# A change to a kernel

A Trainium2 kernel in raw Bass. Each change is traced through the code before it is run; then its result is given, and at the end why.

## The inputs

From the reference program:

~~~python
D_MODEL = 1024
BATCH = 1
SEQ = 256
DEPTH = 2
NORM_EPS = 1e-6
D_FF = 2816
FFN_RES_SCALE = 0.5
A_HEADS = 8
A_HEAD_DIM = 64
A_PATTERNS = ((128, 1), (512, 4), (2048, 16))
A_BLOCK = 128
B_HEADS = 4
B_HEAD_DIM = 128
B_CONV = 4
B_CHUNK = 64
C_D_INNER = 2 * D_MODEL
C_HEAD_DIM = 64
C_HEADS = C_D_INNER // C_HEAD_DIM
C_GROUPS = 4
C_STATE = 128
C_CONV = 4
C_CHUNK = 64
A_WIDTH = A_HEADS * A_HEAD_DIM
B_WIDTH = B_HEADS * B_HEAD_DIM
EVEN_IN = 3 * A_WIDTH + 4 * B_WIDTH + 2 * B_HEADS
C_XBC = C_D_INNER + 2 * C_GROUPS * C_STATE
ODD_IN = C_D_INNER + C_XBC + C_HEADS
N_EVEN = (DEPTH + 1) // 2
N_ODD = DEPTH // 2
CTX_LEN = 256
GRID_W = 64
N_MIXERS = 3
DA_HEADS = 8
DA_HEAD_DIM = 64
DA_V_DIM = 2 * DA_HEAD_DIM
ROPE_F = DA_HEAD_DIM // 4
ROPE_THETA = 10000.0
Q_BLOCK = 128
FN_GROUPS = 8
FN_GROUP_DIM = D_MODEL // FN_GROUPS
HY_ORDER = 2
HY_EMB = 33
HY_BANDS = (HY_EMB - 1) // 2
HY_FILTER_HIDDEN = 64
HY_SIN_FREQ = 1.0
HY_FAST_DECAY = 0.3
HY_SLOW_DECAY = 1.5
TOP_K = 2
def setup_inputs(seed=0):
    out = dict(first_inputs(seed))
    for name, value in second_inputs(seed + 1).items():
        if name != "x":
            out[name + "_2"] = value
    return out
def setup_inputs(seed=0):
    import zlib
    import numpy as np
    out = dict(_drawn_inputs(seed))
    spreads = {}
    factors = {'odd_conv_b': 3.726,
     'ada_b_2': 2.765,
     'norm1_g_2': 8.0,
     'norm2_g_2': 7.253,
     'attn_lq1_2': 64.0,
     'attn_lk1_2': 64.0,
     'attn_lq2_2': 5.387,
     'attn_lk2_2': 4.903,
     'attn_subln_g_2': 8.0,
     'fnet_b_o_2': 59.048,
     'final_g_2': 8.131}
    for name, (base, spread) in spreads.items():
        noise = np.random.default_rng([zlib.crc32(name.encode()), seed]).standard_normal(out[name].shape)
        drawn = base * np.exp(spread * noise) if base else spread * noise
        out[name] = jnp.asarray(drawn.astype(out[name].dtype))
    for name, factor in factors.items():
        out[name] = (out[name] * factor).astype(out[name].dtype)
    return out
~~~

## The kernel

This version passes the check below. Parts that the changes do not touch are left out, as marked.

~~~python
from contextlib import ExitStack
import concourse.bass as bass
from concourse import mybir
F32 = mybir.dt.float32
F32R = mybir.dt.float32r
I32 = mybir.dt.int32
U32 = mybir.dt.uint32
ALU = mybir.AluOpType
ACT = mybir.ActivationFunctionType
AX_X = mybir.AxisListType.X
P = 128
TOKENS = 256
TB = TOKENS // P
DM = 1024
DC = DM // P
BANK = 512
# ... lines 17 to 95 left out
    for tb in range(TB):
# ... lines 97 to 103 left out
    for tb in range(TB):
# ... lines 105 to 112 left out
    for tb in range(TB):
# ... lines 114 to 119 left out
def build_block_kernel(nc, t, const, out):
    ctx = ExitStack()
    with ctx:
# ... lines 123 to 180 left out
        h_ready = sem("h_ready")
# ... lines 182 to 300 left out
        mo_link = sem("mo_link")
# ... lines 302 to 313 left out
        mo_end_y = sem("mo_end_y")
        mo_end_c = sem("mo_end_c")
# ... lines 316 to 405 left out
        y_first = scr[:, 0:2048].rearrange("p (b n) -> p b n", b=TB)
# ... lines 407 to 544 left out
        def _(pool):
# ... lines 546 to 625 left out
            pool.wait_ge(h_ready, n(h_ready))
            pool.dma_start(f_g, const[:, C_DFTG:C_DFTG + 384].rearrange("p (k n) -> p k n", k=3)).then_inc(tab_in, 16)
            pool.dma_start(f_l, const[:, C_DFTL:C_DFTL + 512].rearrange("p (b n) -> p b n", b=TB)).then_inc(tab_in, 16)
            for k in range(2):
                c = slice(4 * k, 4 * k + 4)
# ... lines 631 to 676 left out
            for k, dst in enumerate((y_first, y_second)):
# ... lines 678 to 682 left out
            for tb in range(TB):
                pool.tensor_scalar(y_first[:, tb, :], y_first[:, tb, :], p_gate[:, tb:tb + 1], None, ALU.mult).then_inc(mo_base, 1)
# ... lines 685 to 707 left out
        def _(act):
# ... lines 709 to 806 left out
            def y_high(tb, base, bank, scale, shift):
                t = slice(tb * P, (tb + 1) * P)
# ... lines 809 to 831 left out
            def to_dense():
# ... lines 833 to 837 left out
                half_root(1, h_ready)
# ... lines 839 to 887 left out
            def even():
# ... lines 889 to 920 left out
                def exps(i):
                    act.wait_ge(at_mx, n(at_mx))
                    for tb, k in ((0, slice(0, P)), (1, slice(P, 3 * P))):
# ... lines 924 to 1261 left out
            def fourier():
# ... lines 1263 to 1266 left out
                half_root(1, h_ready)
# ... lines 1268 to 1276 left out
            def experts():
# ... lines 1278 to 1286 left out
                half_root(1, h_ready)
# ... lines 1288 to 1314 left out
                for tb in range(TB):
                    half_root(tb, h_ready)
# ... lines 1317 to 1338 left out
        def _(dve):
# ... lines 1340 to 1378 left out
            def lo_ahead(k):
                lo(k)
                gp[0] -= k
                ahead[0] = k
# ... lines 1383 to 1410 left out
            def y_low(tb, base):
                t = slice(tb * P, (tb + 1) * P)
# ... lines 1413 to 1426 left out
            def add_post(tb, factor):
                dve.wait_ge(bt_done, n(bt_done))
                link(dve.reciprocal(rstd[:, tb:tb + 1], rt[:, tb:tb + 1]))
                for k in range(2):
                    cols = slice(k * BANK, (k + 1) * BANK)
                    dve.scalar_tensor_tensor(xn[:, tb, cols], ps[:, 2 * tb + k, :], rstd[:, tb:tb + 1], wbc[:, cols],
                                             ALU.mult, ALU.mult).then_inc(dve_link, 1)
                for k in range(2):
                    cols = slice(k * BANK, (k + 1) * BANK)
                    dve.wait_ge(dve_link, n(dve_link))
                    dve.scalar_tensor_tensor(h[:, tb, cols], xn[:, tb, cols], factor, h[:, tb, cols],
# ... lines 1438 to 1463 left out
            def gated(ff, tbs=TB, beside=None, scaled=False, sums=None, windows=None, row=False, led=False):
# ... lines 1465 to 1472 left out
                for i, (_, width) in enumerate(s):
# ... lines 1474 to 1485 left out
                    elif not row:
                        lo_ahead(2)
                    dve.wait_ge(silu_done, n(silu_done))
                    dve.wait_ge(gran_used, n.gran(up_end))
                    if scaled:
                        for tb in range(tbs):
                            at = slice(tb * BANK, tb * BANK + width)
# ... lines 1493 to 1556 left out
            def to_dense():
# ... lines 1558 to 1567 left out
                add_half(1, 0).then_inc(h_ready, 1)
# ... lines 1569 to 1578 left out
            def even():
# ... lines 1580 to 1703 left out
                for T in range(TB):
# ... lines 1705 to 1707 left out
                    for i in range(B_HEADS):
                        at = slice(i * P, (i + 1) * P)
# ... lines 1710 to 1712 left out
                for T in range(TB):
                    lo(2)
                    dve.wait_ge(ahi_done, n(ahi_done))
                    at = slice(T * P, (T + 1) * P)
# ... lines 1717 to 1721 left out
            def odd():
# ... lines 1723 to 1739 left out
                def weighted_x(g):
                    cols = slice(g * BANK, (g + 1) * BANK)
                    dve.wait_ge(o_tc, n(o_tc))
                    link(dve.tensor_tensor(eight(o_xdt[:, 0, :]), eight(o_x[:, 0, cols]), bc(of(T_DT, 0, g), C_DIM), ALU.mult))
                    dve.tensor_tensor(eight(o_xd), eight(o_xdt[:, 0, :]), bc(of(T_EDEC, 0, g), C_DIM), ALU.mult)
                    dve.tensor_tensor(eight(o_xdt[:, 1, :]), eight(o_x[:, 1, cols]), bc(of(T_DT, 1, g), C_DIM), ALU.mult).then_inc(og_x, 1)
# ... lines 1746 to 1759 left out
                def gate(g, T):
                    cols = slice(g * BANK, (g + 1) * BANK)
                    x = o_x[:, T, cols]
# ... lines 1763 to 1768 left out
                    dve.tensor_tensor(o_z[:, T, cols], o_z[:, T, cols], x, ALU.mult).then_inc(og_yz, 1)
# ... lines 1770 to 1862 left out
                for T in range(TB):
                    lo(2)
                    dve.wait_ge(og_hi, n(og_hi))
                    for i in range(4):
                        at = slice(T * P, (T + 1) * P)
# ... lines 1868 to 1888 left out
            def add_half(tb, bank, half=None):
                cols = slice(0, DM) if half is None else slice(BANK * half, BANK * half + BANK)
                link(dve.tensor_tensor(xn[:, tb, cols], banks(bank + 2 * tb, 2)[:, cols], wbc[:, cols], ALU.mult))
                return dve.tensor_tensor(h[:, tb, cols], h[:, tb, cols], xn[:, tb, cols], ALU.add)
# ... lines 1893 to 1895 left out
            def diff_attention():
# ... lines 1897 to 1934 left out
                lo_ahead(2)
                maxima(0)
                maxima(1)
                lo_ahead(3)
# ... lines 1939 to 1953 left out
            def fourier():
# ... lines 1955 to 1967 left out
                add_half(1, 0).then_inc(h_ready, 1)
# ... lines 1969 to 1993 left out
            def experts():
                end = gp[0]
                dve.wait_ge(br_done, BR_FNET)
                add_half(0, 4).then_inc(h_first, 1)
                link(dve.tensor_reduce(r_b, ps[:, 2, 0:64].rearrange("p (c e) -> p e c", c=DC), AX_X, ALU.add))
                lo_ahead(2)
                dve.wait_ge(gran_used, end)
                add_half(1, 4, 0).then_inc(h_first, 1)
                add_half(1, 4, 1).then_inc(h_ready, 1)
                half_rstd(0).then_inc(ro_dve, 1)
                for k in range(2):
                    dve.wait_ge(ro_pe, 2 + k)
                    dve.tensor_copy(xt[:, DM + BANK * k:DM + BANK * k + BANK], ps[:, 2 + k, :]).then_inc(ro_dve, 1)
                half_rstd(1).then_inc(ro_dve, 1)
                dve.wait_ge(ro_dve, 4)
                dve.wait_ge(mo_lg, n(mo_lg))
                for tb in range(TB):
                    ins = dve.scalar_tensor_tensor(r_lg[:, tb, :], ps[:, 0, 8 * tb:8 * tb + 8], rstd[:, tb:tb + 1], r_b, ALU.mult, ALU.add)
                link(ins)
                def best(value, oh):
                    link(dve.tensor_reduce(value, r_lg, AX_X, ALU.max))
                    link(dve.tensor_tensor(r_tmp, r_lg, bc(value, 8), ALU.is_ge))
                    link(dve.tensor_tensor(r_tmp, r_tmp, bc_mid(r_rev, TB), ALU.mult))
                    link(dve.tensor_reduce(r_g1, r_tmp, AX_X, ALU.max))
                    link(dve.tensor_tensor(oh, bc_mid(r_rev, TB), bc(r_g1, 8), ALU.is_equal))
                best(r_v1, r_oh1)
                link(dve.scalar_tensor_tensor(r_lg, r_oh1, NEG, r_lg, ALU.mult, ALU.add))
                best(r_v2, r_oh2)
                dve.tensor_tensor(r_q[:, R_SEL:R_SEL + 2, :], r_oh1, r_oh2, ALU.add).then_inc(mo_sel, 1)
                dve.tensor_tensor(r_d, r_v2, r_v1, ALU.subtract).then_inc(mo_sel, 1)
                dve.wait_ge(ro_act, 4)
                link(dve.tensor_scalar(r_g1, r_e, 1.0, None, ALU.add))
                link(dve.reciprocal(r_g1, r_g1))
                link(dve.tensor_tensor(r_g2, r_g1, r_e, ALU.mult))
                def gather_half(k):
                    dve.wait_ge(mo_x, n(mo_x))
                    for c in range(4):
                        cols = slice(c * P, (c + 1) * P)
                        ins = dve.tensor_scalar(mo_xe[k][:, cols], ps[:, 5 + 2 * k, cols],
                                                mod(MOD_A2)(4 * k + c), mod(MOD_B2)(4 * k + c), ALU.mult, ALU.add)
                    ins.then_inc(mo_xc, 1)
                def gather_out():
                    gather_half(0)
                    gather_half(1)
                def gathered_low(k):
                    dve.wait_ge(mo_xh, n(mo_xh))
                    dve.tensor_tensor(act_lo[:, 4 * k:4 * k + 4, 0:P], mo_xe[k].rearrange("p (c n) -> p c n", c=4),
                                      act_hi[:, 4 * k:4 * k + 4, 0:P].bitcast(F32), ALU.subtract).then_inc(mo_xl, 1)
                def gathered():
                    gathered_low(0)
                    gathered_low(1)
                dve.wait_ge(mo_lg, n(mo_lg))
                link(dve.tensor_copy(r_q[:, R_RANK:R_RANK + 2, :], ps[:, 0, 16:32].rearrange("p (b e) -> p b e", b=TB)))
                for tb in range(TB):
                    ins = dve.tensor_scalar(mo_P[:, tb, :], iota[:, 0:P], r_q[:, R_RANK + tb, 0:1], r_q[:, R_SEL + tb, 0:1],
                                            ALU.is_equal, ALU.mult)
                ins.then_inc(mo_link, 1)
                link(dve.tensor_scalar(r_cnt, ps[:, 0, 32:40], P + 0.5, None, ALU.is_ge))
                dve.tensor_copy(r_ids[:, 0:8], iota[:, P:P + 8])
                link(dve.tensor_reduce(r_ids[:, 11:12], r_cnt, AX_X, ALU.add))
                dve.tensor_scalar(r_ids[:, 12:13], r_ids[:, 11:12], N_EXPERTS - 1.0, None, ALU.add)
                dve.tensor_scalar(r_ids[:, 11:12], r_ids[:, 11:12], float(N_EXPERTS), None, ALU.add)
                link(dve.tensor_tensor(r_code, r_cnt, r_rev, ALU.mult))
                for k in range(MAX_EXTRA):
                    link(dve.tensor_reduce(r_ck[:, k:k + 1], r_code, AX_X, ALU.max))
                    dve.tensor_scalar(r_ohk[:, k, :], r_rev, r_ck[:, k:k + 1], None, ALU.is_equal)
                    link(dve.scalar_tensor_tensor(r_code, r_code, r_ck[:, k:k + 1], r_code, ALU.is_lt, ALU.mult))
                link(dve.tensor_scalar(r_ids[:, 8:11], r_ck, -1.0, float(N_EXPERTS), ALU.mult, ALU.add))
                link(dve.tensor_scalar(r_ids[:, 8:11], r_ids[:, 8:11], N_EXPERTS - 1.0, None, ALU.min))
                dve.tensor_copy(eid[:], r_ids[0:1, :]).then_inc(mo_ids, 1)
                for k in range(2):
                    gather_half(k)
                    dve.wait_ge(mo_xc, n.last(mo_xc) + k + 1)
                    gathered_low(k)
                dve.wait_ge(mo_ids, 1)
                def fetched(tb):
                    y = y_first[:, tb, :]
                    dve.wait_ge(mo_base, tb + 1)
                    dve.scalar_tensor_tensor(y, y_second[:, tb, :], p_gate[:, 2 + tb:3 + tb], y, ALU.mult, ALU.add).then_inc(mo_link, 1)
                def fetched_scaled(tb):
                    y = y_first[:, tb, :]
                    dve.wait_ge(mo_link, 2 + 2 * tb)
# ... lines 2076 to 2082 stand in the diff
                    if i == FF_STEPS:
                        gathered()
                def moved_and_fetched(i):
                    if i == GATHERED_AT - 1:
                        dve.wait_ge(ro_act, 5)
                        fetched(0)
                    if i == GATHERED_AT:
                        fetched_scaled(0)
                    moved(i)
                    if i == FF_STEPS - 1:
                        fetched_added(0)
# ... lines 2094 to 2100 stand in the diff
                    start_blocks(n, b)
                    gated(FF2, 1, moved)
                    lo_ahead(2)
                    end_blocks(n)
# ... lines 2105 to 2124 stand in the diff
            dve.memset(xt[:, 0:P + BANK], 0.0)
            dve.memset(epsc[:], EPS).then_inc(rows_c, 1)
            dve.wait_ge(rows_t, 1)
            dve.tensor_copy(colv[:, V_NW:V_NW + 96], ps[:, 0, 0:96]).then_inc(rows_c, 1)
            dve.wait_ge(rows_c, 2)
            start(nw(0, 0))
            gated(FF1, scaled=True)
            dve.wait_ge(rows_t, 2)
            dve.tensor_copy(colv[:, 0:ROWS_A], ps[:, 4, 0:ROWS_A])
            dve.tensor_copy(colv[:, P:P + 96], ps[:, 4, P:P + 96])
            dve.tensor_copy(colv[:, V_ADAB:V_ADAB + 96], ps[:, 4, 256:352])
            dve.tensor_copy(identr[:], ident)
            dve.tensor_copy(negr[:], neg)
            dve.tensor_copy(colv[:, V_N1:V_N1 + 32], ps[:, 4, 352:384]).then_inc(rows_c, 1)
            boundary(0.5, nw(0, 2), 0)
            even()
            boundary(1.0, nw(0, 4), 0)
            gated(FF1, scaled=True, sums=0, windows=SUMS_FIRST)
            boundary(0.5, nw(1, 0), 0)
            gated(FF1, scaled=True, sums=0, windows=SUMS_SECOND)
            mod_columns(0)
            at_sum[0], credit[0] = 0, 0
            boundary(0.5, nw(1, 2), 4)
            odd()
            boundary(1.0, nw(1, 4), 0)
            gated(FF1, scaled=True, beside=context, windows=CTX_WINDOWS)
            to_attention(0.5)
            diff_attention()
            to_dense()
            row_diag(modv[:, MOD_G2:MOD_G2 + 8], rowd)
            gated(FF2, sums=1, windows=SUMS_DENSE, row=True, led=True)
            fourier()
            experts()
        @block.tensor
        def _(pe):
            n = Count()
            gp = [0]
            def three(out_ap, chunk, cols, g, o, width, start, stop):
                hi, lo = act_hi[:, chunk, cols], act_lo[:, chunk, cols]
                whi, wlo = w_hi[:, g % SPLITS, o:o + width], w_lo[:, g % SPLITS, o:o + width]
                pe.matmul(out_ap, hi, whi, start=start, stop=False)
                pe.matmul(out_ap, lo, whi, start=False, stop=False)
                return pe.matmul(out_ap, hi, wlo, start=False, stop=stop)
            def up(k, outs, between=None, ready=None):
                last = sum(granule(g // 2, 0)[0] for g in range(gp[0], gp[0] + k))
                chunk = 0
                for g in range(gp[0], gp[0] + k):
                    c, width, _ = granule(g // 2, g % 2)
                    pe.wait_ge(lo_done, n.gran(g + 1))
                    for i in range(c):
                        if ready is not None and chunk % 4 == 0:
                            pe.wait_ge(ready, n(ready))
                        for base, cols, bank in outs:
                            ins = three(ps[:, bank, 0:width], base + chunk, cols, g, i * width, width,
                                        chunk == 0, chunk == last - 1)
                        chunk += 1
                    ins.then_inc(gran_used, 1)
                    if between:
                        between(g - gp[0])
                gp[0] += k
            def h_transposes(tb, half, bank, first=False):
                if not first:
                    pe.wait_ge(hh_done, n(hh_done))
                for i in range(4):
                    c = 4 * half + i
                    ins = pe.transpose(ps[:, bank + i // 2, (i % 2) * P:(i % 2 + 1) * P], h[:, tb, c * P:(c + 1) * P], ident)
                ins.then_inc(ht_done, 1)
            def lead(bank, first=False):
                for tb in range(TB):
                    for k in range(4):
                        g = gp[0] + k
                        c, width, _ = granule(g // 2, g % 2)
                        pe.wait_ge(lo_done, g + 1)
                        pe.wait_ge(nlo_done, n(nlo_done))
                        for i in range(c):
                            ins = three(ps[:, bank + tb, 0:width], 2 * k + i, slice(tb * P, tb * P + P), g, i * width, width,
                                        k == 0 and i == 0, k == 3 and i == 1)
                        if tb:
                            ins.then_inc(gran_used, 1)
                        if tb == 0 and k == 1:
# ... lines 2205 to 2209 left out
            def down(chunks, first=False, final=False, tbs=TB, alo=False, bank=0, ready=None):
                for i, chunk in enumerate(chunks):
# ... lines 2212 to 2217 left out
                    for tb in range(tbs):
                        for nh in range(2):
                            ins = three(ps[:, bank + 2 * tb + nh, :], chunk, slice(tb * P, tb * P + P), g, nh * BANK, BANK,
# ... lines 2221 to 2223 left out
            def tail(chunks, free=None, act_low=None, bank=0, beside=None):
                for tb in range(TB):
                    if act_low:
                        pe.wait_ge(*act_low[tb])
                    for k, chunk in enumerate(chunks):
                        g = gp[0] + k
                        pe.wait_ge(lo_done, g + 1)
                        for nh in range(2):
                            ins = three(ps[:, bank + 2 * tb + nh, :], chunk, slice(tb * P, tb * P + P), g, nh * BANK, BANK, False, k == 3)
# ... lines 2233 to 2247 left out
            def to_attention():
                for k in range(4):
# ... lines 2250 to 2253 left out
                    for i in range(c):
                        for tb in range(TB):
                            three(ps[:, 4 + tb, 0:width], 2 * k + i, slice(tb * P, tb * P + P), g, i * width, width,
# ... lines 2257 to 2264 left out
            def lead_half(tb, base, bank, beside=None):
                for k in range(4):
# ... lines 2267 to 2271 left out
                    for i in range(c):
                        ins = three(ps[:, bank + tb, 0:width], base + 2 * k + i, slice(tb * P, tb * P + P), g, i * width, width,
# ... lines 2274 to 2283 left out
            def gated(ff, tbs=TB, beside=None, scaled=False, closing=None, sums=None, windows=None, row=False, ready=None, led=False):
                s = steps(ff)
                last = len(s) - 1
                blocks = [slice(tb * P, tb * P + P) for tb in range(tbs)]
# ... lines 2288 to 2348 left out
            def even():
                blocks = [slice(tb * P, tb * P + P) for tb in range(TB)]
# ... lines 2351 to 2378 left out
                def scores(i):
                    r, c = slice((i % 2) * A_DIM, (i % 2 + 1) * A_DIM), i // 2
# ... lines 2381 to 2522 left out
            def odd():
                blocks = [slice(tb * P, tb * P + P) for tb in range(TB)]
# ... lines 2525 to 2538 left out
                def c_times_b(g):
                    for T in range(TB):
                        tok = slice(T * P, T * P + P)
# ... lines 2542 to 2577 left out
                def half_down(chunks, tb, skip=0):
                    for k, chunk in enumerate(chunks):
                        g = gp[0] + skip + k
                        pe.wait_ge(lo_done, g + 1)
                        for nh in range(2):
                            ins = three(ps[:, 2 * tb + nh, :], chunk, slice(tb * P, tb * P + P), g, nh * BANK, BANK,
# ... lines 2584 to 2717 left out
            def diff_attention():
                rows = [slice(tb * P, tb * P + P) for tb in range(TB)]
# ... lines 2720 to 2755 left out
                def scores(u):
# ... lines 2757 to 2759 left out
                    for k in range(2):
                        r = slice(k * DA_DIM, (k + 1) * DA_DIM)
# ... lines 2762 to 2829 left out
                pe.wait_ge(row_read, n(row_read))
                for g in range(8):
                    if g % 4 == 0:
                        pe.wait_ge(ft_w, TB + g // 4 + 1)
                    out_g, z = ps[:, g // 2, (g % 2) * TOKENS:(g % 2 + 1) * TOKENS], f_z[:, g, :]
                    pe.matmul(out_g[:, 0:P + 1], f_g[:, 0, :], z[:, 0:P + 1], start=g % 2 == 0, stop=False)
                    pe.matmul(out_g[:, P + 1:TOKENS], f_g[:, 0, :], z[:, P - 1:0:-1], start=False, stop=False)
                    pe.matmul(out_g[:, 1:P], f_g[:, 1, :], z[:, P + 1:TOKENS], start=False, stop=False)
                    ins = pe.matmul(out_g[:, P + 1:TOKENS], f_g[:, 2, :], z[:, TOKENS - 1:P:-1], start=False, stop=g % 2 == 1)
                    if g % 2:
                        ins.then_inc(ft_x, 1)
                down(range(4), True, bank=4, ready=ft_lo)
                pe.wait_ge(ft_lo, n(ft_lo, 2))
                pe.matmul(ps[:, 2, 0:64], ones, r_wb.rearrange("p c e -> p (c e)"), start=True, stop=True)
                def turn(k):
                    if k == 2:
                        pe.wait_ge(h_first, 3)
                        for c in range(DC):
                            ins = pe.transpose(ps[:, c // 4, (c % 4) * P:(c % 4 + 1) * P], h[:, 0, c * P:(c + 1) * P], ident)
                        ins.then_inc(ro_pe, 1)
                tail(range(4, 8), bank=4, beside=turn)
            def experts():
                def logits(tb, k):
                    for c in range(4 * k, 4 * k + 4):
                        ins = pe.matmul(ps[:, 0, 8 * tb:8 * tb + 8], xt[:, tb * DM + c * P:tb * DM + c * P + P], r_wa[:, c, :],
                                        start=c == 0, stop=c == DC - 1)
                    return ins
                pe.wait_ge(ro_act, 1)
                logits(0, 0)
                logits(0, 1)
                for k in range(2):
                    pe.wait_ge(*((h_ready, 3) if k else (h_first, 4)))
                    for c in range(4):
                        at = (4 * k + c) * P
                        ins = pe.transpose(ps[:, 2 + k, c * P:(c + 1) * P], h[:, 1, at:at + P], ident)
                    ins.then_inc(ro_pe, 1)
                for k in range(2):
                    pe.wait_ge(ro_dve, k + 2)
                    ins = logits(1, k)
                ins.then_inc(mo_lg, 1)
                row_broadcast(sg, 2)
                pe.wait_ge(mo_sel, n(mo_sel))
                s0, s1 = r_q[:, R_SEL, :], r_q[:, R_SEL + 1, :]
                pe.matmul(ps[:, 0, 16:24], strict, s0, start=True, stop=True)
                pe.matmul(ps[:, 0, 24:32], ones, s0, start=True, stop=False)
                pe.matmul(ps[:, 0, 24:32], strict, s1, start=False, stop=True)
                pe.matmul(ps[:, 0, 32:40], ones, s0, start=True, stop=False)
                pe.matmul(ps[:, 0, 32:40], ones, s1, start=False, stop=True).then_inc(mo_lg, 1)
                def gather():
                    pe.wait_ge(mo_link, n(mo_link))
                    for k in range(2):
                        for c in range(4):
                            for tb in range(TB):
                                ins = pe.matmul(ps[:, 5 + 2 * k, c * P:(c + 1) * P], xn[:, tb, (4 * k + c) * P:(4 * k + c + 1) * P],
                                                mo_P[:, tb, :], start=tb == 0, stop=tb == TB - 1)
                        ins.then_inc(mo_x, 1)
                def turn_rows():
                    for k in range(2):
                        for c in range(4):
                            at = (4 * k + c) * P
                            ins = pe.transpose(ps[:, 5 + 2 * k, c * P:(c + 1) * P], mo_rows[:, at:at + P], ident)
                        ins.then_inc(mo_x, 1)
                pe.wait_ge(ro_act, 3)
                gather()
                pe.wait_ge(mo_ids, n(mo_ids))
                n_blocks = pe.value_load(eid[0:1, 11:12], min_val=N_EXPERTS, max_val=N_EXPERTS + MAX_EXTRA)
                with pe.Fori(0, n_blocks) as b:
                    start_blocks(n, b)
                    def beside(i):
                        if i == EVICT_AT:
                            pe.wait_ge(mo_y, n(mo_y))
                        if i == GATHER_AT:
                            pe.wait_ge(rows_io, b * 16 + 16)
                            pe.wait_ge(mo_xc, b * 2 + 2)
                            n(mo_x, 2)
                            turn_rows()
                    gated(FF2, 1, beside, ready=mo_xl)
                    end_blocks(n)
                pe.wait_ge(mo_p, n(mo_p))
                for tb in range(TB):
# ... lines 2910 to 2918 stand in the diff
            for _ in range(3):
                pe.matmul(ps[:, 3, :], xt[:, 0:P], xt[:, P:P + BANK], start=True, stop=True)
            pe.wait_ge(boot, BOOT)
            pe.transpose(ps[:, 0, 0:96], scr[0:96, 2 * P:3 * P], ident[0:96, 0:96]).then_inc(rows_t, 1)
            def more_rows():
                pe.wait_ge(boot_later, 16 * LATER)
                pe.transpose(ps[:, 4, 0:ROWS_A], scr[0:ROWS_A, 0:P], ident[0:ROWS_A, 0:ROWS_A])
                pe.transpose(ps[:, 4, P:P + 96], scr[0:96, P:2 * P], ident[0:96, 0:96])
                pe.transpose(ps[:, 4, 256:384], scr[:, 3 * P:4 * P], ident).then_inc(rows_t, 1)
            pe.wait_ge(rows_c, 2)
            h_transposes(0, 0, 6, True)
            h_transposes(0, 1, 0, True)
            lead(4, True)
            tail(gated(FF1, scaled=True, closing=more_rows), 0)
            lead(4)
            chunks, act_low = even()
            tail(chunks, 0, act_low)
            lead(4)
            tail(gated(FF1, scaled=True, sums=0, windows=SUMS_FIRST), 0)
            lead(4)
            tail(gated(FF1, scaled=True, sums=0, windows=SUMS_SECOND), 4)
            lead(0)
            chunks, act_low = odd()
            tail(chunks, 0, act_low)
            lead(4)
            tail(gated(FF1, scaled=True, windows=CTX_WINDOWS))
            to_attention()
            diff_attention()
            to_dense()
            tail(gated(FF2, sums=1, windows=SUMS_DENSE, row=True, led=True))
            fourier()
            experts()
_INS = ["x", "norm_w", "ffn_w_gate", "ffn_w_up", "ffn_w_down", "even_w_in", "even_conv_w", "even_a_log",
        "even_dt_bias", "even_head_norm_w", "even_w_out", "odd_w_in", "odd_conv_w", "odd_conv_b", "odd_dt_bias",
        "odd_a_log", "odd_d_skip", "odd_out_norm_w", "odd_w_out", "c_2", "ctx_2", "c_ctx_2", "ada_w_2", "ada_b_2",
        "norm1_g_2", "norm2_g_2", "attn_w_qkv_2", "attn_lq1_2", "attn_lk1_2", "attn_lq2_2", "attn_lk2_2",
        "attn_subln_g_2", "attn_w_o_2", "fnet_w_o_2", "fnet_b_o_2", "ff_w1_2", "ff_w3_2", "ff_w2_2",
        "moe_router_2", "moe_w1_2", "moe_w3_2", "moe_w2_2", "final_g_2"]
def kernel(**inputs):
    import numpy as _np
    import concourse.bacc as _bacc
    from concourse.bass_utils import run_bass_kernel_spmd as _run
    nc = _bacc.Bacc("TRN2", target_bir_lowering=False, num_devices=1, dynamic_dma_scratch_size=1024)
    arrays, args = {}, {}
    for name in _INS:
        a = _np.ascontiguousarray(inputs[name])
        arrays[f"in_{name}"] = a
        args[name] = nc.dram_tensor(f"in_{name}", a.shape, mybir.dt.from_np(a.dtype), kind="ExternalInput").ap()
    c = host_constants()
    arrays["constants"] = c
    const = nc.dram_tensor("constants", c.shape, F32, kind="ExternalInput").ap()
    out = nc.dram_tensor("out", (1, TOKENS, DM), F32, kind="ExternalOutput").ap()
    build_block_kernel(nc, args, const, out)
    r = _run(nc, [arrays], core_ids=[0])
    return r.results[0]["out"]
~~~

## The check

Each version is built for the chip and then run in the instruction-level simulator with its race detector on. The run must end, and the outputs must be finite and agree with the reference within bounds. A version can fail by a data race, a semaphore race, a deadlock, NaN or inf, wrong values, a read of memory that it has not written, or a refusal by the build. The simulator fills memory that was never written with NaN and refuses most reads of bytes that still belong to an earlier tile.

## Change 1, to the kernel above

~~~diff
--- before.py
+++ after.py
@@ -2076,7 +2076,7 @@
                     dve.tensor_tensor(y, y, wbc[:], ALU.mult).then_inc(mo_link, 1)
                 def fetched_added(tb):
                     dve.wait_ge(mo_link, 3 + 2 * tb)
-                    dve.tensor_tensor(h[:, tb, :], h[:, tb, :], y_first[:, tb, :], ALU.add)
+                    return dve.tensor_tensor(h[:, tb, :], h[:, tb, :], y_first[:, tb, :], ALU.add)
                 def moved(i):
                     if i == GATHERED_AT:
                         gather_out()
@@ -2094,7 +2094,6 @@
                         fetched(1)
                     if i == FF_STEPS:
                         fetched_scaled(1)
-                        fetched_added(1)
                 last = dve.value_load(eid[0:1, 12:13], min_val=N_EXPERTS - 1, max_val=N_EXPERTS + MAX_EXTRA - 1)
                 first_gran, first_ahead, first_at = gp[0], ahead[0], dict(n.at)
                 with dve.Fori(0, last) as b:
@@ -2105,20 +2104,21 @@
                 gp[0], ahead[0], n.at = first_gran, first_ahead, first_at
                 start_blocks(n, last)
                 gated(FF2, 1, moved_and_fetched)
-                lo_ahead(2)
                 n.block = None
                 dve.wait_ge(ctx_in, 48)
                 dve.wait_ge(mo_end, n(mo_end))
                 for nh in range(2):
                     cols = slice(nh * BANK, (nh + 1) * BANK)
                     dve.tensor_tensor(mo_ye[:, cols], ps[:, nh, :], wbc[:, cols], ALU.mult).then_inc(mo_end_y, 1)
-                for nh in range(2):
-                    cols = slice(nh * BANK, (nh + 1) * BANK)
-                    for tb in range(TB):
+                fetched_added(1).then_inc(mo_link, 1)
+                for tb in range(TB):
+                    if tb:
+                        dve.wait_ge(mo_link, 6)
+                    for nh in range(2):
+                        cols = slice(nh * BANK, (nh + 1) * BANK)
                         dve.wait_ge(mo_end_c, n(mo_end_c))
                         ins = dve.tensor_tensor(h[:, tb, cols], h[:, tb, cols], ps[:, LAST_BANK[nh][tb], :], ALU.add)
-                        if nh:
-                            ins.then_inc(h_ready, 1)
+                    ins.then_inc(h_ready, 1)
                 for tb in range(TB):
                     link(half_rstd(tb))
                     dve.scalar_tensor_tensor(xn[:, tb, :], h[:, tb, :], rstd[:, tb:tb + 1], fin_g, ALU.mult, ALU.mult).then_inc(fin, 1)
@@ -2910,9 +2910,10 @@
                     ins = pe.transpose(ps[:, 3, tb * P:(tb + 1) * P], mo_PG[:, tb, :], ident)
                 ins.then_inc(mo_end, 1)
                 pe.wait_ge(mo_ptc, n(mo_ptc))
-                for nh in range(2):
-                    pe.wait_ge(mo_end_y, n(mo_end_y))
-                    for tb in range(TB):
+                for tb in range(TB):
+                    for nh in range(2):
+                        if tb == 0:
+                            pe.wait_ge(mo_end_y, n(mo_end_y))
                         pe.matmul(ps[:, LAST_BANK[nh][tb], :], mo_PT[:, tb, :], mo_ye[:, nh * BANK:(nh + 1) * BANK],
                                   start=True, stop=True).then_inc(mo_end_c, 1)
             pe.wait_ge(rows_c, 1)
~~~

### Trace

1. The hunks in order.
 - `fetched_added` now returns its instruction. It reads `h[:, tb]` and `y_first[:, tb]`, and writes `h[:, tb]`.
 - `fetched_added(1)` leaves step `i == FF_STEPS` of the last block.
 - `lo_ahead(2)` after the last block's `gated` is removed. It touches `w_lo`, `lo_done`, and the host variables `gp` and `ahead`.
 - `fetched_added(1).then_inc(mo_link, 1)` is added after the two `mo_ye` products.
 - The final DVE adds run with `tb` outside and `nh` inside. A wait `mo_link >= 6` precedes `tb` 1, and `h_ready` is incremented once per `tb`.
 - The PE's final matmuls also run with `tb` outside, and the `mo_end_y` waits occur only at `tb == 0`. Banks come from `LAST_BANK[nh][tb]`.

2. Is 6 the right value for `mo_link`? The increments are:
 - the last `mo_P` write: 1
 - `fetched(0)`: 2
 - `fetched_scaled(0)`, waiting for `2 + 0`: 3
 - `fetched(1)`: 4
 - `fetched_scaled(1)`, waiting for `2 + 2 = 4`: 5
 - `fetched_added(1)`, waiting for `3 + 2 = 5`: 6

 `fetched_added(0)` waits for 3 and increments nothing. These calls sit in the peeled last block or after it, so the runtime loop does not multiply them. Every increment printed is from the DVE in program order, and the PE's only printed wait is `n(mo_link)` in `gather`, which wants 1. Value 6 is reached, and only by the moved add.

3. Does the wait on 6 deadlock the DVE? `fetched_added(1)` is issued before it, and its own wait on 5 depends on earlier DVE work. That work depends on `mo_base >= 2`, which the Pool supplies through its two `p_gate` products, as before. No PE result is needed between `fetched_added(1)` and its increment, so there is no cycle.

4. Is the read of `h` after that add ordered? The Trainium skill's VectorE page says that the DRAIN does not make a same-engine read-after-write safe and that a semaphore does.
 - For `tb` 1, `dve.wait_ge(mo_link, 6)` stands before the first `h[:, 1, cols]` read.
 - For `tb` 0, `fetched_added(0)` has no increment, but it precedes both `mo_ye` products on the strict FIFO. Each product increments `mo_end_y`, the PE waits for it, and the DVE waits for the PE's `mo_end_c`. That chain carries the earlier write.
 - Formerly the same chain covered `fetched_added(1)`. Now that add is behind the products, so the chain no longer covers it, which is what the explicit wait replaces.

 The new dependency is closed.

5. Can `y_first[:, 1]` be overwritten before its later read? It is `scr[:, 1024:2048]`. Between its old and new places, the printed DVE writes go to `mo_ye`. The allocation of `mo_ye` is left out, so an alias cannot be excluded from print. Nothing else printed writes `scr` in this window; the Pool's last printed product on `y_first` precedes `fetched(1)`. The ACT's final roots wait for `h_ready`, whose fourth increment follows `fetched_added(1)` in the DVE queue. No overwrite is shown.

6. Trace the PE. Before any of these matmuls it waits for `mo_ptc`, so both `mo_PT` blocks are under the same guard as before.
 - (tb 0, nh 0): waits for `mo_end_y` 1 and reads `mo_ye[:, 0:512]`.
 - (0, 1): waits for 2 and reads `mo_ye[:, 512:1024]`.
 - (1, 0) and (1, 1): no wait, but the same queue has already passed 2.

 Both halves are written before use. `n(mo_end_y)` is called twice in total, as before.

7. Might a target bank still be read by the `mo_ye` products, which read banks 0 and 1? `LAST_BANK` is left out. Compare each pair with its former guard. (0, 0) had `mo_end_y >= 1` and keeps it. Pair nh 0, tb 1 had 1 and now has 2. Both nh 1 pairs had 2 and keep 2. No matmul has a weaker guard on those reads.

8. Does the DVE consume the right completion? The PE increments `mo_end_c` in order (tb 0, nh 0), (0, 1), (1, 0), (1, 1). The DVE's `n(mo_end_c)` gives 1, 2, 3, 4 in the same nested order, with the same `LAST_BANK[nh][tb]`. The TensorE page states that matmuls complete in program order, so count 1 is the first bank and count 4 the last. Had only one side been swapped, count 2 would guard the wrong bank; both are swapped.

9. Could the PE write a bank that the DVE is reading? In both versions the PE issues later matmuls without awaiting DVE reads of earlier banks, so sharing one bank among the four outputs would already have destroyed sums. The table itself is unprinted. With four distinct banks, the changed order adds no pair.

10. `h_ready`: its printed increments are one in `to_dense`, one in `fourier`, and one at `add_half(1, 4, 1)`. The new loop adds one after (0, nh 1) and one after (1, nh 1), giving 4 and 5, as before. `ins` is the `nh == 1` add and the `nh == 0` add precedes it on the FIFO, so 4 means that row 0 is complete. The ACT calls `half_root(tb, h_ready)` for `tb` 0 and then 1, matching.

11. Value 4 now arrives while row 1's final adds are still to come, so `half_root(0)` may overlap the DVE reads of both row-1 banks and perhaps PE writes there. Is its scratch one of those banks? The body is left out. By name and argument it roots row `tb`; an output in PSUM is not shown. This remains an unseen point, not a demonstrated conflict.

12. Removal of `lo_ahead(2)`. Does it take away lows that the PE needs? `lo_ahead` runs `lo(k)`, rewinds `gp` by k and records `ahead`. Before the experts loop one such call prepares the first block's first two granules, and each loop block ends with one for its successor. The peeled block restores `first_gran` and `first_ahead`, so it starts with two ready. Its own remaining lows are inside `gated`, whose code is the same as for the other blocks. The removed call made granules for a block that does not exist: the PE runs `n_blocks` blocks and the DVE runs `last = n_blocks - 1` plus one. After its loop the PE calls only the final transposes and `LAST_BANK` matmuls, with no `lo_done` wait.

13. Could another queue wait for those two increments of `lo_done`? The weight-load and cast loops are left out. A load reusing a slot waits for an old granule's use. Loads stopping at, or a few granules past, the last block would need only the real granules' counts unless the staging were about two slots deep. No printed line waits for the extra ones. The removed waits inside `lo` protect its own reads and writes; the following products have their own `mo_end` and `ctx_in` waits.

14. The final norm: `half_rstd(tb)` and the `xn` write follow both rows' adds. Row 1's add is covered through `h_ready` 5 to the ACT and back, as before. Operands are unchanged in dtype and shape, and each final DVE add has one PSUM input.

15. Weighing. The riskiest new access is the final read of `h[:, 1, cols]` after the moved add, closed by `dve.wait_ge(mo_link, 6)` with its count worked out above. The swapped orders agree on PE and DVE, and the PE's waits are no weaker. What stays open lies in unprinted code: the place of `mo_ye`, the scratch of `half_root`, and any consumer of the two surplus lows. The printed lines show no fault, so the forecast is a pass.

Verdict before the run: it passes the check (chance of passing: 85 in 100).

### Result

The version passed the check. It also gave the right result on a Trainium2 chip.

## Why change 1 passed

A near version failed with a data race:

~~~text
RaceCondition: Single-core race (core 0)
READ(h) without proper synchronization with prior op WRITE(h) which is DVE instruction #2367, but this READ is only synchronized with DVE instructions through #2366.
Prior Instruction I-8170 : DVE TensorTensor wait:S[mo_link]>=5 out=[dt.float32@h_set+1024:[[2048, 128], [1, 1024]]] in=[dt.float32@h_set+1024:[[2048, 128], [1, 1024]], dt.float32@scr_set+1024:[[12800, 128], [1, 1024]]] op=AluOpType.add 
Current Instruction I-8176 : DVE TensorTensor wait:S[mo_end_c]>=3 out=[dt.float32@h_set+1024:[[2048, 128], [1, 512]]] in=[dt.float32@h_set+1024:[[2048, 128], [1, 512]], dt.float32@ps_set+2560:[[4096, 128], [1, 512]]] op=AluOpType.add 
~~~

From that version to this one:

~~~diff
--- before.py
+++ after.py
@@ -2077,5 +2077,5 @@
                 def fetched_added(tb):
                     dve.wait_ge(mo_link, 3 + 2 * tb)
-                    dve.tensor_tensor(h[:, tb, :], h[:, tb, :], y_first[:, tb, :], ALU.add)
+                    return dve.tensor_tensor(h[:, tb, :], h[:, tb, :], y_first[:, tb, :], ALU.add)
                 def moved(i):
                     if i == GATHERED_AT:
@@ -2111,6 +2111,8 @@
                     cols = slice(nh * BANK, (nh + 1) * BANK)
                     dve.tensor_tensor(mo_ye[:, cols], ps[:, nh, :], wbc[:, cols], ALU.mult).then_inc(mo_end_y, 1)
-                fetched_added(1)
+                fetched_added(1).then_inc(mo_link, 1)
                 for tb in range(TB):
+                    if tb:
+                        dve.wait_ge(mo_link, 6)
                     for nh in range(2):
                         cols = slice(nh * BANK, (nh + 1) * BANK)
~~~

The riskiest point is row 1 of `h`. In the kernel before the change, `fetched_added(1)` stood before the two `mo_ye` products. The chain `mo_end_y`, PE matmul, `mo_end_c` then carried its write to the final adds without a semaphore of its own.

The change moves the add behind those products, so `mo_end_c` no longer vouches for it. The near version had exactly that order with a bare `fetched_added(1)`. Its I-8170 (wait `mo_link>=5`) writes `h_set+1024`. I-8176, with `mo_end_c>=3`, reads the same place but is synchronized only through DVE instruction #2366, while the write is #2367. #2366 is likely the second `mo_ye` product.

This version returns the instruction, adds `.then_inc(mo_link, 1)`, and puts `dve.wait_ge(mo_link, 6)` before the row 1 reads. The earlier increments number 1 for `mo_P` and 4 for `fetched` and `fetched_scaled`, so only the moved add can supply the sixth. Row 0 keeps the old chain, because `fetched_added(0)` still precedes the products.

The deciding rule is on the VectorE page: DRAIN does not make a same-engine read-after-write safe, and a semaphore does. The message agrees. PE and DVE both run `tb` outside `nh`, so the `mo_end_c` counts 1 to 4 name the same banks on both sides.

The trace in hindsight. The forecast was right. Step 4 decided it, with the count in step 2: it saw that the products' chain no longer covers the moved add and that the wait on 6 replaces it. The near version's message confirms this. Steps 5, 7, 9, 11, 13 and 14 leaned in part on left-out code: the place of `mo_ye`, `LAST_BANK`, the scratch of `half_root`, the consumers of the two surplus lows, and the body of `half_rstd`. The simulator pass settles those doubts for the checker, and the right result on the chip is a separate observation. The near message also places the (tb 1, nh 0) sum at `ps_set+2560`, which is bank 5.

To carry over. When a DVE write is moved behind the instruction whose semaphore chain used to cover it, check that a later DVE read of the same bytes waits, directly or through another engine, for an increment on the moved write or on a DVE compute instruction behind it, or stands behind an explicit drain, and count every earlier increment of that semaphore.
